# Modulated layer with convolution, gated recurrence and product-key expert lookup

A Trainium2 kernel in Tile, and a series of changes to it. Each change is traced through the code, then its result is given.

The kernel runs one layer over 640 tokens in five tiles of 128: modulated layer norm, a gated convolution branch and a bidirectional gated linear recurrence, an output projection, and a product-key expert layer. Most large matmuls split each operand into a high and a low F32R part and sum three products into a PSUM bank, with weights streamed through the three-slot `wraw` tag and the two-slot `whi` and `wlo` tags. Routing in `query` picks 16 experts per head; tiles 0 and 1 fetch expert rows by indirect DMA in the generator `gather_gen`, while the other three tiles run all 128 blocks of experts densely with routing weights kept in `g_d`. SBUF pools are opened and closed by phase, with `rout` and `rp` on the right side, and the build places each pool against those open at that time. Semaphores come from the recorded reads and writes of each tile, and a slot is reused once its earlier tile has been read for the last time.

## The inputs

The reference program's inputs, by name, type and shape:

~~~text
x_prompt: float32 [1, 128, 2048]
x_sample: float32 [1, 512, 2048]
state_rglru: float32 [1, 1, 2, 1024]
c: float32 [1, 2048]
c_ctx: float32 [2048]
w_ada: float32 [1, 2048, 12288]
b_ada: float32 [1, 12288]
w_in: float32 [1, 2048, 4096]
conv_w: float32 [1, 31, 1024]
conv_b: float32 [1, 1024]
conv_ln_g: float32 [1, 1024]
conv_ln_b: float32 [1, 1024]
lru_conv_w: float32 [1, 4, 1024]
lru_conv_b: float32 [1, 1024]
lru_wa: float32 [1, 2, 16, 64, 64]
lru_ba: float32 [1, 2, 1024]
lru_wx: float32 [1, 2, 16, 64, 64]
lru_bx: float32 [1, 2, 1024]
lru_lam: float32 [1, 2, 1024]
w_out: float32 [1, 2048, 2048]
ln1_g: float32 [1, 2048]
ln1_b: float32 [1, 2048]
w_query: float32 [1, 2048, 2048]
sub_keys: float32 [1, 8, 2, 128, 128]
peer_u: float32 [1, 16384, 2048]
peer_v: float32 [1, 16384, 2048]
ln2_g: float32 [1, 2048]
ln2_b: float32 [1, 2048]
~~~

## The kernel

This version passes the check below.

~~~python
from contextlib import ExitStack
import concourse.bass as bass
import concourse.tile as tile
from concourse import mybir
from concourse._compat import with_exitstack
F32 = mybir.dt.float32
F32R = mybir.dt.float32r
U32 = mybir.dt.uint32
AF = mybir.ActivationFunctionType
ALU = mybir.AluOpType
AX = mybir.AxisListType
D = 2048
KT = 16
NB_TOK = 256
NA_TOK = 384
NT = 5
GAP = 143
W = 655
ALPHA = 2.0 ** 0.25
EPS = 1e-6
PSUM = bass.MemoryType.PSUM
DRAM = bass.MemoryType.DRAM
P_CONVW, P_CONVB, P_CLG, P_CLB, P_LCW, P_LCB, P_BA, P_BX, P_LAM, P_H0 = 0, 31, 32, 33, 34, 38, 39, 41, 43, 45
NPAR = 47
@with_exitstack
def layer_kernel(ctx: ExitStack, tc: tile.TileContext, i: dict, y_p: bass.AP, y_s: bass.AP, st_o: bass.AP):
    nc = tc.nc
    V, S, G, T, Q = nc.vector, nc.scalar, nc.gpsimd, nc.tensor, nc.sync
    def pool(stack, name, bufs=1, **kw):
        return stack.enter_context(tc.tile_pool(name=name, bufs=bufs, **kw))
    dram = pool(ctx, "dram", space=DRAM)
    x1_d = [dram.tile([128, D], F32, name=f"x1_d{t}") for t in range(NT)]
    u2_d = [dram.tile([128, D], F32, name=f"u2_d{t}") for t in range(NT)]
    g_d = [dram.tile([128, 128, 32], F32, name=f"g_d{b}") for b in range(12)]
    mod_d = {s: dram.tile([2, D], F32, name=f"mod_d{s}") for s in (2, 3, 4, 5)}
    const = pool(ctx, "const")
    ident = const.tile([128, 128], F32, name="ident")
    iota = const.tile([128, 128], F32, name="iota")
    Q.dma_start(ident, i["consts"][:, 0:128])
    Q.dma_start(iota, i["consts"][:, 128:256])
    par = const.tile([128, 8, NPAR], F32, name="par")
    Q.dma_start(par, i["par"])
    neghalf = const.tile([128, 1], F32, name="neghalf")
    V.memset(neghalf, -0.5)
    ones = const.tile([128, 128], F32, name="ones")
    V.memset(ones, 1.0 / 1024.0)
    sp4 = const.tile([128, 8, 2], F32, name="sp4")
    sp8n = const.tile([128, 8, 2], F32, name="sp8n")
    hla = pool(ctx, "hla", 2)
    w_p = pool(ctx, "w", 2)
    def split(raw, eng=None):
        n = raw.shape[1:]
        hi = w_p.tile([128, *n], F32R, name="whi", tag="whi")
        lo = w_p.tile([128, *n], F32R, name="wlo", tag="wlo")
        S.copy(hi, raw)
        (eng or V).tensor_tensor(lo, raw, hi.bitcast(F32), op=ALU.subtract)
        return hi, lo
    def load_w(src):
        raw = w_p.tile([128, *src.shape[1:]], F32, name="wraw", tag="wraw", bufs=3)
        Q.dma_start(raw, src)
        return raw
    def mm3(out, ah, al, bh, bl, first, last):
        T.matmul(out, ah, bh, start=first, stop=False)
        T.matmul(out, ah, bl, start=False, stop=False)
        T.matmul(out, al, bh, start=False, stop=last)
    def rstd_of(p, mv, n):
        r = p.tile([128, n], F32, name="rstd", tag="rstd", bufs=3)
        V.tensor_scalar(r, mv, EPS, None, op0=ALU.add)
        G.tensor_tensor(r, r, neghalf.to_broadcast([128, n]), op=ALU.pow)
        return r
    def ln_stats(p, x):
        st = p.tile([128, 4, 6], F32, name="bst", tag="bst", bufs=2)
        for q in range(4):
            V.bn_stats(st[:, q, :], x[:, q * 512:(q + 1) * 512])
        mv = p.tile([128, 2], F32, name="bmv", tag="bmv", bufs=2)
        V.bn_aggr(mv, st)
        return mv[:, 0:1], rstd_of(p, mv[:, 1:2], 1)
    es_ps = ExitStack()
    ps_ada = pool(es_ps, "ps_ada", 1, space=PSUM)
    ps_mm = pool(es_ps, "ps_mm", 5, space=PSUM)
    ps_tp = pool(es_ps, "ps_tp", 2, space=PSUM)
    es_hlb = ExitStack()
    hlb = pool(es_hlb, "hlb", 2)
    es_y = ExitStack()
    ybig = pool(es_y, "ybig", 1)
    def tp_bank():
        return ps_tp.tile([128, 512], F32, name="tp", tag="tp")
    def mm_bank():
        return ps_mm.tile([128, 512], F32, name="mm", tag="mm")
    ccs = const.tile([128, KT, 2], F32, name="ccs")
    sT = const.tile([128, KT, 32], F32, name="sT")
    Q.dma_start(ccs, i["cc"])
    V.memset(sT, 0.0)
    sgc = const.tile([128, KT, 2], F32, name="sgc")
    S.activation(sgc, ccs, AF.Sigmoid)
    V.tensor_tensor(sT[:, :, 0:2], sgc, ccs, op=ALU.mult)
    modT = {s: const.tile([128, KT, 2], F32, name=f"modT{s}") for s in (0, 1)}
    def ada_piece(bank, wa, s, kt, j0, n):
        for j in range(n):
            T.matmul(
                bank[32 * (j0 + j):32 * (j0 + j) + 32, :],
                sT[:, kt, :],
                wa[:, j * 512:(j + 1) * 512],
                start=(kt == 0),
                stop=(kt == KT - 1),
                tile_position=(0, 32 * (j0 + j)),
            )
    def ada_finish(bank, s):
        ba = const.tile([128, 512], F32, name="ba", tag="ba", bufs=1)
        Q.dma_start(ba, i["b_ada"][:, s, :])
        mrow = const.tile([128, 512], F32, name="mrow", tag="mrow", bufs=1)
        V.tensor_tensor(mrow, bank, ba, op=ALU.add)
        if s in (1, 4):
            V.tensor_scalar(mrow, mrow, 1.0, None, op0=ALU.add)
        if s in (0, 1):
            tp = tp_bank()
            for b in range(4):
                T.transpose(tp[:, b * 128:(b + 1) * 128], mrow[:, b * 128:(b + 1) * 128], ident)
            V.tensor_copy(
                modT[s].rearrange("p (j b) g -> p b j g", b=4),
                tp.rearrange("p (b j r) -> p b j r", b=4, j=4)[:, :, :, 0:2],
            )
        else:
            for j in range(4):
                Q.dma_start(mod_d[s][:, j * 512:(j + 1) * 512], mrow[32 * j:32 * j + 2, :])
    w_ada = i["w_ada"]
    def ada_gen(s, p, wide):
        bank = ps_ada.tile([128, 512], F32, name="adab", tag="adab")
        for kt in range(KT):
            for h in range(0, 2048, wide):
                wa = p.tile([128, wide], F32, name="wa", tag="wa")
                Q.dma_start(wa, w_ada[kt * 128:(kt + 1) * 128, s * 2048 + h:s * 2048 + h + wide])
                ada_piece(bank, wa, s, kt, h // 512, wide // 512)
                yield
        ada_finish(bank, s)
        yield
    uhi_b = hlb.tile([128, KT, NB_TOK], F32R, name="uhi_b", tag="hlb")
    ulo_b = hlb.tile([128, KT, NB_TOK], F32R, name="ulo_b", tag="hlb")
    uhi_a = hla.tile([128, KT, NA_TOK], F32R, name="uhi_a", tag="hla")
    ulo_a = hla.tile([128, KT, NA_TOK], F32R, name="ulo_a", tag="hla")
    with ExitStack() as es:
        adp = pool(es, "ada0", 4)
        xp = pool(es, "xp", 2)
        xnT = ybig.tile([128, KT, 640], F32, name="xnT", tag="ybig")
        for t in range(NT):
            x = xp.tile([128, D], F32, name="x", tag="x")
            if t == 0:
                Q.dma_start(x, i["x_prompt"][0])
            else:
                Q.dma_start(x, i["x_sample"][0, (t - 1) * 128:t * 128])
                er = xp.tile([128, 1024], F32, name="er", tag="er", bufs=1)
                ec = xp.tile([128, 1024], F32, name="ec", tag="ec", bufs=1)
                for h in range(2):
                    Q.dma_start(er[h * 64:(h + 1) * 64], i["er"][2 * (t - 1) + h:2 * (t - 1) + h + 1].broadcast_to([64, 1024]))
                    if t == 1:
                        Q.dma_start(ec[h * 64:(h + 1) * 64], i["ec"])
                if t == 1:
                    ec_keep = ec
                V.tensor_tensor(x[:, 0:1024], x[:, 0:1024], er, op=ALU.add)
                V.tensor_tensor(x[:, 1024:2048], x[:, 1024:2048], ec_keep, op=ALU.add)
            mu, rs = ln_stats(xp, x)
            xn = x
            V.tensor_scalar(xn, x, mu, rs, op0=ALU.subtract, op1=ALU.mult)
            for q in range(4):
                tp = tp_bank()
                for b in range(4):
                    k = 4 * q + b
                    T.transpose(tp[:, b * 128:(b + 1) * 128], xn[:, k * 128:(k + 1) * 128], ident)
                S.copy(xnT[:, 4 * q:4 * q + 4, t * 128:(t + 1) * 128], tp.rearrange("p (b n) -> p b n", b=4))
        for s in (1, 0):
            for _ in ada_gen(s, adp, 1024):
                pass
        sc, sh = modT[1], modT[0]
        for k in range(KT):
            V.tensor_scalar(xnT[:, k, 0:128], xnT[:, k, 0:128], sc[:, k, 0:1], sh[:, k, 0:1], op0=ALU.mult, op1=ALU.add)
            V.tensor_scalar(xnT[:, k, 128:640], xnT[:, k, 128:640], sc[:, k, 1:2], sh[:, k, 1:2], op0=ALU.mult, op1=ALU.add)
            S.copy(uhi_b[:, k, :], xnT[:, k, 0:256])
            S.copy(uhi_a[:, k, :], xnT[:, k, 256:640])
            V.tensor_tensor(ulo_b[:, k, :], xnT[:, k, 0:256], uhi_b[:, k, :].bitcast(F32), op=ALU.subtract)
            V.tensor_tensor(ulo_a[:, k, :], xnT[:, k, 256:640], uhi_a[:, k, :].bitcast(F32), op=ALU.subtract)
    def proj(src, mt, hl):
        hi_b, lo_b, hi_a, lo_a = hl
        pb, pa = mm_bank(), mm_bank()
        for half in range(2):
            raw = load_w(src[mt, :, half * 8:half * 8 + 8, :])
            wh, wl = split(raw, G)
            for kk in range(8):
                k = half * 8 + kk
                f, l = k == 0, k == KT - 1
                a_h, a_l = wh[:, kk, :], wl[:, kk, :]
                ob, oa = pb[:, 0:NB_TOK], pa[:, 0:NA_TOK]
                T.matmul(ob, a_h, hi_b[:, k, :], start=f, stop=False)
                T.matmul(oa, a_h, hi_a[:, k, :], start=f, stop=False)
                T.matmul(ob, a_h, lo_b[:, k, :], start=False, stop=False)
                T.matmul(oa, a_h, lo_a[:, k, :], start=False, stop=False)
                T.matmul(ob, a_l, hi_b[:, k, :], start=False, stop=l)
                T.matmul(oa, a_l, hi_a[:, k, :], start=False, stop=l)
        return pb[:, 0:NB_TOK], pa[:, 0:NA_TOK]
    def gapped(ap, off):
        b = ap[:, off:off + 2 * GAP].rearrange("p (a n) -> p a n", n=GAP)[:, :, 0:128]
        a = ap[:, off + GAP + 128:off + GAP + 512]
        return b, a
    def two(ap):
        return ap.rearrange("p (a n) -> p a n", n=128)
    with ExitStack() as es:
        ada_p = pool(es, "ada1", 2)
        tmp = pool(es, "tmp", 12)
        wgp = pool(es, "wgp", 2)
        ybuf = ybig.tile([128, KT, W], F32, name="ybuf", tag="ybig")
        ns = const.tile([128, 16], F32, name="ns")
        def tt(name):
            return tmp.tile([128, 688], F32, name=name, tag="tmp")
        adas = [g for s in (2, 4, 3, 5) for g in [ada_gen(s, ada_p, 1024)]]
        def ada_step(n):
            for _ in range(n):
                while adas:
                    try:
                        next(adas[0])
                        break
                    except StopIteration:
                        adas.pop(0)
        lam = par[:, :, P_LAM:P_LAM + 2]
        sm = [const.tile([128, 8, 2], F32, name=f"sm{n}") for n in range(4)]
        V.tensor_scalar(sm[0], lam, -1.0, None, op0=ALU.mult)
        V.tensor_tensor(sm[1], lam, sm[0], op=ALU.min)
        S.activation(sm[1], sm[1], AF.Exp)
        V.tensor_scalar(sm[2], sm[1], 2.0, None, op0=ALU.add)
        V.reciprocal(sm[2], sm[2])
        V.tensor_tensor(sm[1], sm[1], sm[2], op=ALU.mult)
        V.tensor_tensor(sm[2], sm[1], sm[1], op=ALU.mult)
        V.memset(sm[3], 1.0 / 19.0)
        for n in range(8, -1, -1):
            V.tensor_tensor(sm[3], sm[3], sm[2], op=ALU.mult)
            V.tensor_scalar(sm[3], sm[3], 1.0 / (2 * n + 1), None, op0=ALU.add)
        V.tensor_tensor(sm[3], sm[3], sm[1], op=ALU.mult)
        V.tensor_scalar(sm[0], sm[0], 0.0, 4.0, op0=ALU.max, op1=ALU.mult)
        V.scalar_tensor_tensor(sp4, sm[3], 8.0, sm[0], op0=ALU.mult, op1=ALU.add)
        V.tensor_scalar(sp8n, sp4, -2.0, None, op0=ALU.mult)
        u1 = (uhi_b, ulo_b, uhi_a, ulo_a)
        for c in range(8):
            pb, pa = proj(i["w_in"], 8 + c, u1)
            ada_step(4)
            sg = tt("sg")
            S.activation(sg[:, 0:256], pb, AF.Sigmoid)
            S.activation(sg[:, 256:640], pa, AF.Sigmoid)
            pb, pa = proj(i["w_in"], c, u1)
            ada_step(4)
            z = tt("z")
            zb, za = gapped(z, 15)
            V.tensor_tensor(zb, two(pb), two(sg[:, 0:256]), op=ALU.mult)
            V.tensor_tensor(za, pa, sg[:, 256:640], op=ALU.mult)
            G.memset(z[:, 0:15], 0.0)
            G.memset(z[:, 143:158], 0.0)
            G.memset(z[:, 670:685], 0.0)
            co = ybuf[:, c, :]
            V.tensor_scalar(co, z[:, 0:W], par[:, c, 0:1], par[:, c, P_CONVB:P_CONVB + 1], op0=ALU.mult, op1=ALU.add)
            for k in range(1, 31):
                V.scalar_tensor_tensor(co, z[:, k:k + W], par[:, c, k:k + 1], co, op0=ALU.mult, op1=ALU.add)
        halves = ((0, 328), (328, 327))
        def ch_sum(src):
            banks = [tp_bank(), tp_bank()]
            for c in range(8):
                for b, (o, n) in zip(banks, halves):
                    T.matmul(b[:, 0:n], ones, src(c)[:, o:o + n], start=(c == 0), stop=(c == 7))
            return banks
        def conv_norm():
            banks = ch_sum(lambda c: ybuf[:, c, :])
            for c in range(8):
                for b, (o, n) in zip(banks, halves):
                    V.tensor_tensor(ybuf[:, c, o:o + n], ybuf[:, c, o:o + n], b[:, 0:n], op=ALU.subtract)
            def sq(c):
                s = tt("sq")
                S.activation(s[:, 0:W], ybuf[:, c, :], AF.Square)
                return s
            sqs = {}
            def src(c):
                if c not in sqs:
                    sqs[c] = sq(c)
                return sqs[c]
            banks = ch_sum(src)
            v, r, h = tt("v"), tt("r"), tt("h")
            for b, (o, n) in zip(banks, halves):
                V.tensor_scalar(v[:, o:o + n], b[:, 0:n], EPS, None, op0=ALU.add)
            v, r, h = v[:, 0:W], r[:, 0:W], h[:, 0:W]
            S.activation(r, v, AF.Sqrt)
            V.reciprocal(r, r)
            V.tensor_tensor(h, r, r, op=ALU.mult)
            V.scalar_tensor_tensor(h, h, -0.5, v, op0=ALU.mult, op1=ALU.mult)
            V.scalar_tensor_tensor(r, h, 1.5, r, op0=ALU.add, op1=ALU.mult)
            for c in range(8):
                co = ybuf[:, c, :]
                g, b = par[:, c, P_CLG:P_CLG + 1], par[:, c, P_CLB:P_CLB + 1]
                V.tensor_tensor(co, co, r, op=ALU.mult)
                s = tt("s")
                S.activation(s[:, 0:W], co, AF.Sigmoid, scale=g, bias=b)
                V.tensor_scalar(co, co, g, b, op0=ALU.mult, op1=ALU.add)
                V.tensor_tensor(co, co, s[:, 0:W], op=ALU.mult)
        for c in range(8):
            pb, pa = proj(i["w_in"], 24 + c, u1)
            ada_step(4)
            wg = wgp.tile([128, 4, 128], F32, name="wg", tag="wg")
            Q.dma_start(wg, i["wg"][:, c])
            rx = tt("rx")
            rb, ra = gapped(rx, 2)
            S.copy(rb, two(pb))
            S.copy(ra, pa)
            G.memset(rx[:, 0:2], 0.0)
            G.memset(rx[:, 130:145], 0.0)
            G.memset(rx[:, 657:658], 0.0)
            xr = tt("xr")
            xr = xr[:, 0:W]
            lw = lambda k: par[:, c, P_LCW + k:P_LCW + k + 1]
            V.tensor_scalar(xr, rx[:, 0:W], lw(0), par[:, c, P_LCB:P_LCB + 1], op0=ALU.mult, op1=ALU.add)
            for k in range(1, 4):
                V.scalar_tensor_tensor(xr, rx[:, k:k + W], lw(k), xr, op0=ALU.mult, op1=ALU.add)
            pb, pa = proj(i["w_in"], 16 + c, u1)
            ada_step(4)
            tg = tt("tg")
            gb, ga = gapped(tg, 0)
            S.activation(gb, two(pb), AF.Gelu_apprx_tanh)
            S.activation(ga, pa, AF.Gelu_apprx_tanh)
            gates = []
            for d in range(2):
                for m, pb_ in ((0, P_BA), (1, P_BX)):
                    g = tt("gate")
                    for o, n in halves:
                        tp = tp_bank()
                        T.matmul(tp[:, 0:n], wg[:, 2 * d + m, :], xr[:, o:o + n], start=True, stop=True)
                        S.activation(g[:, o:o + n], tp[:, 0:n], AF.Sigmoid, bias=par[:, c, pb_ + d:pb_ + d + 1])
                    gates.append(g[:, 0:W])
            ths = []
            for d in range(2):
                th = tt("th")[:, 0:W]
                S.activation(th, gates[2 * d], AF.Tanh, scale=sp4[:, c, d:d + 1])
                ths.append(th)
            for d in range(2):
                S.activation(gates[2 * d], gates[2 * d], AF.Exp, scale=sp8n[:, c, d:d + 1])
            sqs_ = []
            for d in range(2):
                sq = tt("sq")[:, 0:W]
                S.activation(sq, ths[d], AF.Sqrt)
                sqs_.append(sq)
            hs = []
            for d in range(2):
                e0, ix, th, sq = gates[2 * d], gates[2 * d + 1], ths[d], sqs_[d]
                V.tensor_scalar(e0, e0, 0.5, 0.5, op0=ALU.mult, op1=ALU.add)
                V.scalar_tensor_tensor(th, th, 1.0, e0, op0=ALU.add, op1=ALU.mult)
                V.scalar_tensor_tensor(th, th, -2.0, e0, op0=ALU.add, op1=ALU.mult)
                G.tensor_tensor(ix, ix, xr, op=ALU.mult)
                V.tensor_tensor(sq, sq, th, op=ALU.mult)
                V.tensor_scalar(th, th, -2.0, -1.0, op0=ALU.mult, op1=ALU.add)
                V.scalar_tensor_tensor(ix, sq, -2.0, ix, op0=ALU.mult, op1=ALU.mult)
                h0 = par[:, c, P_H0 + d:P_H0 + d + 1]
                if d == 0:
                    V.tensor_tensor_scan(sq[:, 0:128], th[:, 0:128], ix[:, 0:128], 0.0, ALU.mult, ALU.add)
                    V.tensor_tensor_scan(sq[:, GAP:W], th[:, GAP:W], ix[:, GAP:W], h0, ALU.mult, ALU.add)
                    V.tensor_copy(ns[:, c:c + 1], sq[:, 127:128])
                else:
                    V.tensor_tensor_scan(sq[:, 127::-1], th[:, 127::-1], ix[:, 127::-1], 0.0, ALU.mult, ALU.add)
                    V.tensor_tensor_scan(sq[:, W - 1:GAP - 1:-1], th[:, W - 1:GAP - 1:-1], ix[:, W - 1:GAP - 1:-1], h0, ALU.mult, ALU.add)
                    V.tensor_copy(ns[:, 8 + c:9 + c], sq[:, 0:1])
                hs.append(sq)
            yr = ybuf[:, 8 + c, :]
            for o, n in ((0, 128), (GAP, 512)):
                G.tensor_tensor(hs[0][:, o:o + n], hs[0][:, o:o + n], hs[1][:, o:o + n], op=ALU.add)
                V.tensor_tensor(yr[:, o:o + n], hs[0][:, o:o + n], tg[:, o:o + n], op=ALU.mult)
            if c == 0:
                conv_norm()
        ada_step(1000)
        tp = tp_bank()
        T.transpose(tp[0:16, 0:128], ns, ident)
        nso = const.tile([16, 128], F32, name="nso")
        V.tensor_copy(nso, tp[0:16, 0:128])
        Q.dma_start(st_o.rearrange("a b d (c p) -> (a b d c) p", p=128), nso)
        yhi_b = hlb.tile([128, KT, NB_TOK], F32R, name="yhi_b", tag="hlb")
        ylo_b = hlb.tile([128, KT, NB_TOK], F32R, name="ylo_b", tag="hlb")
        yhi_a = hla.tile([128, KT, NA_TOK], F32R, name="yhi_a", tag="hla")
        ylo_a = hla.tile([128, KT, NA_TOK], F32R, name="ylo_a", tag="hla")
        for k in range(KT):
            yb, ya = (ybuf[:, k, 0:2 * GAP].rearrange("p (a n) -> p a n", n=GAP)[:, :, 0:128], ybuf[:, k, GAP + 128:W])
            S.copy(two(yhi_b[:, k, :]), yb)
            S.copy(yhi_a[:, k, :], ya)
            V.tensor_tensor(two(ylo_b[:, k, :]), yb, two(yhi_b[:, k, :].bitcast(F32)), op=ALU.subtract)
            V.tensor_tensor(ylo_a[:, k, :], ya, yhi_a[:, k, :].bitcast(F32), op=ALU.subtract)
    es_y.close()
    es_c = ExitStack()
    cp = pool(es_c, "cp", 1)
    rout = pool(ctx, "rout", 1, side="right")
    ids = rout.tile([128, 2, 128], U32, name="ids")
    gts = rout.tile([128, NT, 128], F32, name="gts")
    ij = rout.tile([128, 3, 2, 128], F32, name="ij")
    es_r = ExitStack()
    rp = pool(es_r, "rp", 1, side="right")
    x1 = [cp.tile([128, D], F32, name=f"x1_{t}") for t in range(NT)]
    def load_x(t):
        if t == 0:
            Q.dma_start(x1[0], i["x_prompt"][0])
            return
        Q.dma_start(x1[t], i["x_sample"][0, (t - 1) * 128:t * 128])
        for n, c0 in (("er", 0), ("ec", 1024)):
            e = cp.tile([128, 1024], F32, name="bc", tag="bc", bufs=4)
            for h in range(2):
                hs = slice(h * 64, (h + 1) * 64)
                Q.dma_start(e[hs], i["ec"] if n == "ec" else i["er"][2 * (t - 1) + h:2 * (t - 1) + h + 1].broadcast_to([64, 1024]))
            G.tensor_tensor(x1[t][:, c0:c0 + 1024], x1[t][:, c0:c0 + 1024], e, op=ALU.add)
    rr = [0]
    def alt(pattern):
        rr[0] += 1
        return pattern[rr[0] % len(pattern)]
    def w_out(yh, yl, ts, pattern):
        for ng in range(4):
            cs = slice(ng * 512, (ng + 1) * 512)
            g1b = {}
            for g in sorted({min(t, 1) for t in ts}):
                g1b[g] = cp.tile([128, 512], F32, name="g1b", tag="g1b", bufs=2)
                Q.dma_start(g1b[g], mod_d[2][g:g + 1, cs].broadcast_to([128, 512]))
            banks = [mm_bank() for _ in ts]
            for kq in range(8):
                raw = load_w(i["w_out"][kq * 256:(kq + 1) * 256, cs].rearrange("(k p) n -> p k n", p=128))
                wh, wl = split(raw, alt(pattern))
                for kk in range(2):
                    k = 2 * kq + kk
                    for n in range(len(ts)):
                        sl = slice(n * 128, (n + 1) * 128)
                        mm3(banks[n], yh[:, k, sl], yl[:, k, sl], wh[:, kk, :], wl[:, kk, :], k == 0, k == KT - 1)
            for n, t in enumerate(ts):
                if ng == 0:
                    load_x(t)
                tm = cp.tile([128, 512], F32, name="tm", tag="tm", bufs=2)
                V.tensor_tensor(tm, banks[n], g1b[min(t, 1)], op=ALU.mult)
                V.scalar_tensor_tensor(x1[t][:, cs], x1[t][:, cs], ALPHA, tm, op0=ALU.mult, op1=ALU.add)
    def norm(p, x):
        mu, rs = ln_stats(p, x)
        nm = p.tile([128, 1], F32, name="nm", tag="nm", bufs=2)
        V.tensor_scalar(nm, mu, rs, -1.0, op0=ALU.mult, op1=ALU.mult)
        S.activation(x, x, AF.Identity, scale=rs, bias=nm)
    def affine(x, g, b):
        for h in range(2):
            cs = slice(h * 1024, (h + 1) * 1024)
            gt_ = cp.tile([128, 1024], F32, name="bc", tag="bc", bufs=4)
            Q.dma_start(gt_, g[:, cs].broadcast_to([128, 1024]))
            bt_ = cp.tile([128, 1024], F32, name="bc", tag="bc", bufs=4)
            Q.dma_start(bt_, b[:, cs].broadcast_to([128, 1024]))
            V.tensor_tensor(x[:, cs], x[:, cs], gt_, op=ALU.mult)
            V.tensor_tensor(x[:, cs], x[:, cs], bt_, op=ALU.add)
    def norm_pair(ts, hi, lo):
        for n, t in enumerate(ts):
            xx, g = x1[t], min(t, 1)
            norm(cp, xx)
            affine(xx, i["ln1_g"], i["ln1_b"])
            Q.dma_start(x1_d[t], xx)
            norm(cp, xx)
            affine(xx, mod_d[4][g:g + 1, :], mod_d[3][g:g + 1, :])
            if t < 2:
                Q.dma_start(u2_d[t], xx)
            for q in range(4):
                tp = tp_bank()
                for b in range(4):
                    k = 4 * q + b
                    T.transpose(tp[:, b * 128:(b + 1) * 128], xx[:, k * 128:(k + 1) * 128], ident)
                dst = (slice(None), slice(4 * q, 4 * q + 4), slice(n * 128, (n + 1) * 128))
                src = tp.rearrange("p (b n) -> p b n", b=4)
                S.copy(hi[dst], src)
                V.tensor_tensor(lo[dst], src, hi[dst].bitcast(F32), op=ALU.subtract)
    def top16(vals, idx, src, n):
        V.max(vals[:, 0:8], src)
        V.max_index(idx[:, 0:8], vals[:, 0:8], src)
        s2 = rp.tile([128, 128], F32, name="s2", tag="s2", bufs=1)
        V.match_replace(s2[:, 0:n], vals[:, 0:8], src, -3.0e38)
        V.max(vals[:, 8:16], s2[:, 0:n])
        V.max_index(idx[:, 8:16], vals[:, 8:16], s2[:, 0:n])
    def query(uh, ul, ts, pattern, tick):
        nt = len(ts)
        N = nt * 128
        def rt(shape, name, dt=F32, bufs=2):
            return rp.tile([128, *shape], dt, name=name, tag=name, bufs=bufs)
        for h in range(8):
            kT = rt([2, 128], "kT")
            Q.dma_start(kT, i["keysT"][:, 2 * h:2 * h + 2, :])
            tv, ti = rt([3, 2, 16], "tv"), rt([3, 2, 16], "ti", U32)
            for p in range(2):
                m = 2 * h + p
                bank = mm_bank()
                for half in range(2):
                    raw = load_w(i["w_query"][m, :, half * 8:half * 8 + 8, :])
                    wh, wl = split(raw, alt(pattern))
                    for kk in range(8):
                        k = half * 8 + kk
                        mm3(bank[:, 0:N], wh[:, kk, :], wl[:, kk, :], uh[:, k, :], ul[:, k, :], k == 0, k == KT - 1)
                qT = rt([NA_TOK], "qT")
                S.copy(qT[:, 0:N], bank[:, 0:N])
                tp = tp_bank()
                for n in range(nt):
                    T.matmul(tp[:, n * 128:(n + 1) * 128], qT[:, n * 128:(n + 1) * 128], kT[:, p, :], start=True, stop=True)
                s = rt([NA_TOK], "s")
                S.copy(s[:, 0:N], tp[:, 0:N])
                for n in range(nt):
                    top16(tv[:, n, p, :], ti[:, n, p, :], s[:, n * 128:(n + 1) * 128], 128)
                tick()
            cand = rt([3, 112], "cand", bufs=1)
            for c0, a0, na, nb in ((0, 0, 4, 16), (64, 4, 12, 4)):
                V.tensor_tensor(
                    cand[:, 0:nt, c0:c0 + na * nb].rearrange("p t (a b) -> p t a b", a=na),
                    tv[:, 0:nt, 0, a0:a0 + na].unsqueeze(3).to_broadcast([128, nt, na, nb]),
                    tv[:, 0:nt, 1, 0:nb].unsqueeze(2).to_broadcast([128, nt, na, nb]), op=ALU.add)
            tsv, tsp = rt([3, 16], "tsv"), rt([3, 16], "tsp", U32)
            for n in range(nt):
                top16(tsv[:, n, :], tsp[:, n, :], cand[:, n, :], 112)
            tsv, tsp = tsv[:, 0:nt, :], tsp[:, 0:nt, :]
            e = rt([3, 16], "e")[:, 0:nt, :]
            V.tensor_tensor(e, tsv, tsv[:, :, 0:1].to_broadcast([128, nt, 16]), op=ALU.subtract)
            S.activation(e, e, AF.Exp)
            z = rt([3], "z")[:, 0:nt]
            V.tensor_reduce(z, e, axis=AX.X, op=ALU.add)
            V.reciprocal(z, z)
            hk = slice(16 * h, 16 * h + 16)
            V.tensor_tensor(gts[:, ts[0]:ts[-1] + 1, hk], e, z.unsqueeze(2).to_broadcast([128, nt, 16]), op=ALU.mult)
            pu = rt([4, 3, 16], "pu", U32, bufs=1)[:, :, 0:nt, :]
            pf = rt([4, 3, 16], "pf", bufs=1)[:, :, 0:nt, :]
            V.tensor_scalar(pu[:, 0], tsp, 4, None, op0=ALU.logical_shift_right)
            V.tensor_scalar(pu[:, 1], tsp, 15, None, op0=ALU.bitwise_and)
            V.tensor_scalar(pu[:, 2], tsp, 2, None, op0=ALU.logical_shift_right)
            V.tensor_scalar(pu[:, 3], tsp, 3, None, op0=ALU.bitwise_and)
            for x in range(4):
                V.tensor_copy(pf[:, x], pu[:, x])
            V.tensor_scalar(pf[:, 2], pf[:, 2], -12.0, None, op0=ALU.add)
            msk = rt([3, 16], "msk")[:, 0:nt, :]
            V.tensor_scalar(msk, pf[:, 0], 4.0, None, op0=ALU.is_ge)
            for x in range(2):
                V.tensor_tensor(pf[:, 2 + x], pf[:, 2 + x], pf[:, x], op=ALU.subtract)
                V.tensor_tensor(pf[:, 2 + x], pf[:, 2 + x], msk, op=ALU.mult)
                V.tensor_tensor(pf[:, x], pf[:, x], pf[:, 2 + x], op=ALU.add)
            tif = rt([3, 2, 16], "tif", bufs=1)[:, 0:nt]
            V.tensor_copy(tif, ti[:, 0:nt])
            rs = []
            for p in range(2):
                oh = rt([3, 16, 16], "oh", bufs=1)[:, 0:nt]
                full = [128, nt, 16, 16]
                V.tensor_tensor(oh, pf[:, p].unsqueeze(3).to_broadcast(full),
                                iota[:, 0:16].unsqueeze(1).unsqueeze(1).to_broadcast(full), op=ALU.is_equal)
                V.tensor_tensor(oh, oh, tif[:, :, p, :].unsqueeze(2).to_broadcast(full), op=ALU.mult)
                if ts[0] == 0:
                    r = rt([3, 16], "r")[:, 0:nt, :]
                else:
                    r = ij[:, :, p, hk]
                V.tensor_reduce(r, oh, axis=AX.X, op=ALU.add)
                rs.append(r)
            if ts[0] == 0:
                V.scalar_tensor_tensor(rs[0], rs[0], 128.0, rs[1], op0=ALU.mult, op1=ALU.add)
                V.tensor_copy(ids[:, :, hk], rs[0])
    TB, TA = (0, 1), (2, 3, 4)
    w_out(yhi_b, ylo_b, TB, (G, V))
    u2hi_b = hlb.tile([128, KT, NB_TOK], F32R, name="u2hi_b", tag="hlb")
    u2lo_b = hlb.tile([128, KT, NB_TOK], F32R, name="u2lo_b", tag="hlb")
    norm_pair(TB, u2hi_b, u2lo_b)
    w_out(yhi_a, ylo_a, TA, (G, G, V))
    u2hi_a = hla.tile([128, KT, NA_TOK], F32R, name="u2hi_a", tag="hla")
    u2lo_a = hla.tile([128, KT, NA_TOK], F32R, name="u2lo_a", tag="hla")
    norm_pair(TA, u2hi_a, u2lo_a)
    query(u2hi_b, u2lo_b, TB, (G, V), lambda: None)
    es_c.close()
    es_hlb.close()
    gp = pool(ctx, "gp", 1)
    def row_tile(name):
        return gp.tile([128, D], F32, name=name, tag="rows", bufs=3)
    def final(t, acc):
        def bc(src, name):
            r = row_tile(name)
            Q.dma_start(r, src.broadcast_to([128, D]))
            return r
        g2b = bc(mod_d[5][min(t, 1):min(t, 1) + 1, :], "g2b")
        x1t = row_tile("x1t")
        Q.dma_start(x1t, x1_d[t])
        V.tensor_tensor(acc, acc, g2b, op=ALU.mult)
        V.scalar_tensor_tensor(acc, x1t, ALPHA, acc, op0=ALU.mult, op1=ALU.add)
        mu, rs = ln_stats(gp, acc)
        V.tensor_scalar(acc, acc, mu, rs, op0=ALU.subtract, op1=ALU.mult)
        V.tensor_tensor(acc, acc, bc(i["ln2_g"], "lg2"), op=ALU.mult)
        V.tensor_tensor(acc, acc, bc(i["ln2_b"], "lb2"), op=ALU.add)
        Q.dma_start(y_p[0] if t == 0 else y_s[0, (t - 1) * 128:t * 128], acc)
    NBLK = 16
    def gather_gen():
        def gather(src, t, p):
            r = row_tile("rows")
            G.indirect_dma_start(out=r, out_offset=None, in_=src, in_offset=bass.IndirectOffsetOnAxis(ap=ids[:, t, p:p + 1], axis=0))
            return r
        ctxs = {}
        def tile_ctx(t):
            if t not in ctxs:
                u = gp.tile([128, D], F32, name="urow", tag="urow", bufs=1)
                Q.dma_start(u, u2_d[t])
                acc = gp.tile([128, D], F32, name="gacc", tag="gacc", bufs=1)
                coef = gp.tile([128, 128], F32, name="coef", tag="coef", bufs=2)
                dots = gp.tile([128, 128], F32, name="dots", tag="dots", bufs=2)
                ctxs[t] = (u, acc, coef, dots)
            return ctxs[t]
        def ustep(t, p):
            u, _, coef, dots = tile_ctx(t)
            r = gather(i["peer_u"], t, p)
            V.scalar_tensor_tensor(r, r, 1.0, u, op0=ALU.mult, op1=ALU.mult, accum_out=dots[:, p:p + 1])
            if p % NBLK == NBLK - 1:
                sl = slice(p + 1 - NBLK, p + 1)
                S.activation(coef[:, sl], dots[:, sl], AF.Gelu_apprx_tanh)
                V.tensor_tensor(coef[:, sl], coef[:, sl], gts[:, t, sl], op=ALU.mult)
        def vstep(t, p):
            _, acc, coef, _ = tile_ctx(t)
            r = gather(i["peer_v"], t, p)
            if p == 0:
                V.tensor_scalar(acc, r, coef[:, 0:1], None, op0=ALU.mult)
            else:
                V.scalar_tensor_tensor(acc, r, coef[:, p:p + 1], acc, op0=ALU.mult, op1=ALU.add)
            if p == 127:
                final(t, acc)
        seq = [(t, p) for t in range(2) for p in range(128)]
        for n in range(len(seq) + NBLK):
            if n < len(seq):
                ustep(*seq[n])
                yield
            if n >= NBLK:
                vstep(*seq[n - NBLK])
                yield
    gg = gather_gen()
    def gsteps(n):
        for _ in range(n):
            next(gg, None)
    query(u2hi_a, u2lo_a, TA, (G,), lambda: gsteps(2))
    es_r.close()
    es_ps.close()
    NS = 48
    ahead = []
    gep = pool(ctx, "gep", 3)
    ps_s = pool(ctx, "ps_s", 2, space=PSUM)
    def s_stage(e):
        sps = ps_s.tile([128, NA_TOK], F32, name="sps", tag="sps")
        for half in range(2):
            raw = load_w(i["peer_uT"][e, :, half * 8:half * 8 + 8, :])
            wh, wl = split(raw)
            for kk in range(8):
                k = half * 8 + kk
                T.matmul(sps, wh[:, kk, :], u2hi_a[:, k, :], start=(k == 0), stop=False)
                T.matmul(sps, wh[:, kk, :], u2lo_a[:, k, :], start=False, stop=False)
                T.matmul(sps, wl[:, kk, :], u2hi_a[:, k, :], start=False, stop=(k == KT - 1))
        ge = gep.tile([128, NA_TOK], F32, name="ge", tag="ge")
        S.activation(ge, sps, AF.Gelu_apprx_tanh)
        return ge
    with ExitStack() as es:
        sp_ = pool(es, "gst", 2)
        ps_t = pool(es, "ps_t", 1, space=PSUM)
        ps_g = pool(es, "ps_g", 4, space=PSUM)
        for td in range(3):
            tp = ps_t.tile([128, 512], F32, name="tpg", tag="tpg")
            T.transpose(tp[:, 0:128], ij[:, td, 0, :], ident)
            T.transpose(tp[:, 128:256], ij[:, td, 1, :], ident)
            T.transpose(tp[:, 256:384], gts[:, td + 2, :], ident)
            ijgT = sp_.tile([128, 3, 128], F32, name="ijgT", tag="ijgT")
            S.copy(ijgT, tp[:, 0:384].rearrange("p (a n) -> p a n", a=3))
            nij = sp_.tile([128, 2, 128], F32, name="nij", tag="nij")
            V.tensor_scalar(nij[:, 0], ijgT[:, 0], -1.0, None, op0=ALU.mult)
            V.tensor_scalar(nij[:, 1], ijgT[:, 2], -1.0, None, op0=ALU.mult)
            for tb in range(4):
                st = sp_.tile([128, 128, 32], F32, name="gst", tag="gst")
                for t4 in range(8):
                    bank = ps_g.tile([128, 4, 128], F32, name="gps", tag="gps")
                    for tt_ in range(4):
                        n = tb * 32 + t4 * 4 + tt_
                        A = sp_.tile([128, 128], F32, name="A", tag="A", bufs=3)
                        B = sp_.tile([128, 128], F32, name="B", tag="B", bufs=3)
                        if n % 3:
                            S.activation(A, iota, AF.Abs, bias=nij[:, 0, n:n + 1])
                            S.activation(A, A, AF.Relu, scale=nij[:, 1, n:n + 1], bias=ijgT[:, 2, n:n + 1])
                        else:
                            V.tensor_scalar(A, iota, ijgT[:, 0, n:n + 1], ijgT[:, 2, n:n + 1], op0=ALU.is_equal, op1=ALU.mult)
                        V.tensor_scalar(B, iota, ijgT[:, 1, n:n + 1], None, op0=ALU.is_equal)
                        T.matmul(bank[:, tt_, :], B, A, start=True, stop=True)
                    S.copy(st[:, :, t4 * 4:t4 * 4 + 4], bank.rearrange("p t i -> p i t"))
                    gsteps(1)
                    if t4 % 2 == 1 and len(ahead) < NS:
                        e = len(ahead)
                        ge = s_stage(e)
                        d_ = dram.tile([128, NA_TOK], F32, name=f"ge_d{e}")
                        Q.dma_start(d_, ge)
                        ahead.append(d_)
                Q.dma_start(g_d[td * 4 + tb], st)
    with ExitStack() as es:
        dp = pool(es, "dp", 1)
        ps_v = pool(es, "ps_v", 6, space=PSUM)
        vacc = dp.tile([128, 3, D], F32, name="vacc")
        CI = 8
        for q in range(128 // CI):
            wt = []
            for ii in range(CI):
                e = q * CI + ii
                if ii % 4 == 0:
                    gt = dp.tile([128, 4, 12, 32], F32, name="gt", tag="gt", bufs=2)
                    for b in range(12):
                        Q.dma_start(gt[:, :, b, :], g_d[b][:, e:e + 4, :])
                if e < NS:
                    ge = gep.tile([128, NA_TOK], F32, name="ge", tag="ge")
                    Q.dma_start(ge, ahead[e])
                else:
                    ge = s_stage(e)
                V.tensor_tensor(ge, ge, gt[:, ii % 4].rearrange("p b t -> p (b t)"), op=ALU.mult)
                eh = dp.tile([128, NA_TOK], F32R, name="eh", tag="eh", bufs=CI + 1)
                el = dp.tile([128, NA_TOK], F32R, name="el", tag="el", bufs=CI + 1)
                S.copy(eh, ge)
                V.tensor_tensor(el, ge, eh.bitcast(F32), op=ALU.subtract)
                wt.append((eh, el))
                gsteps(1 if e < NS else 2)
            for cb in range(4):
                cs = slice(cb * 512, (cb + 1) * 512)
                banks = [ps_v.tile([128, 512], F32, name="vps", tag="vps") for _ in range(3)]
                for i2 in range(CI // 2):
                    e = q * CI + 2 * i2
                    raw = load_w(i["peer_v"][e * 128:(e + 2) * 128, cs].rearrange("(i p) n -> p i n", p=128))
                    vh, vl = split(raw, G)
                    for x in range(2):
                        ii = 2 * i2 + x
                        eh, el = wt[ii]
                        for t in range(3):
                            sl = slice(t * 128, (t + 1) * 128)
                            mm3(banks[t], eh[:, sl], el[:, sl], vh[:, x, :], vl[:, x, :], ii == 0, ii == CI - 1)
                for t in range(3):
                    if q == 0:
                        S.copy(vacc[:, t, cs], banks[t])
                    else:
                        V.tensor_tensor(vacc[:, t, cs], vacc[:, t, cs], banks[t], op=ALU.add)
                gsteps(1 if e < NS else 3)
        gsteps(10000)
        for t in range(3):
            final(t + 2, vacc[:, t, :])
def _arrays(inp):
    import numpy as np
    a = {}
    f = lambda k: np.asarray(inp[k])
    a["x_prompt"], a["x_sample"] = f("x_prompt"), f("x_sample")
    a["cc"] = np.stack([f("c_ctx").reshape(KT, 128), f("c").reshape(KT, 128)], -1).transpose(1, 0, 2)
    a["w_ada"] = f("w_ada")[0]
    ba = f("b_ada").reshape(6, 4, 512)
    bp = np.zeros((4, 32, 6, 512), np.float32)
    for g in range(2):
        bp[:, g] = ba.transpose(1, 0, 2)
    a["b_ada"] = bp.reshape(128, 6, 512)
    a["w_in"] = f("w_in")[0].reshape(KT, 128, 32, 128).transpose(2, 1, 0, 3)
    a["w_out"] = f("w_out")[0]
    a["w_query"] = f("w_query")[0].reshape(KT, 128, 16, 128).transpose(2, 1, 0, 3)
    a["keysT"] = f("sub_keys")[0].reshape(16, 128, 128).transpose(2, 0, 1)
    rows = [f("conv_w")[0], f("conv_b"), f("conv_ln_g"), f("conv_ln_b"), f("lru_conv_w")[0], f("lru_conv_b"),
            f("lru_ba")[0], f("lru_bx")[0], f("lru_lam")[0], f("state_rglru").reshape(2, 1024)]
    a["par"] = np.concatenate(rows, 0).reshape(NPAR, 8, 128).transpose(2, 1, 0)
    wg = np.zeros((2, 64, 8, 2, 2, 2, 64), np.float32)
    for m, k in enumerate(("lru_wa", "lru_wx")):
        w = f(k)[0].reshape(2, 8, 2, 64, 64)
        for b in range(2):
            wg[b, :, :, :, m, b, :] = w[:, :, b].transpose(2, 1, 0, 3)
    a["wg"] = wg.reshape(128, 8, 4, 128)
    a["peer_u"], a["peer_v"] = f("peer_u")[0], f("peer_v")[0]
    a["peer_uT"] = a["peer_u"].reshape(128, 128, KT, 128).transpose(0, 3, 2, 1)
    for k in ("ln1_g", "ln1_b", "ln2_g", "ln2_b"):
        a[k] = f(k)
    om = (1.0 / (10000.0 ** (np.arange(512, dtype=np.float32) / np.float32(512)))).astype(np.float32)
    for k, n in (("er", 8), ("ec", 64)):
        p = np.arange(n, dtype=np.float32)[:, None] * om
        a[k] = np.concatenate([np.sin(p), np.cos(p)], -1).astype(np.float32)
    a["consts"] = np.concatenate([np.eye(128, dtype=np.float32), np.tile(np.arange(128, dtype=np.float32), (128, 1))], 1)
    return {k: np.ascontiguousarray(v) for k, v in a.items()}
_OUTS = {"y_prompt": (1, 128, 2048), "y_sample": (1, 512, 2048), "new_state": (1, 1, 2, 1024)}
def _program(arrays):
    import concourse.bacc as _bacc
    nc = _bacc.Bacc("TRN2", target_bir_lowering=False, num_devices=1)
    aps = {k: nc.dram_tensor("in_" + k, a.shape, mybir.dt.from_np(a.dtype), kind="ExternalInput").ap() for k, a in arrays.items()}
    outs = [nc.dram_tensor(k, s, F32, kind="ExternalOutput").ap() for k, s in _OUTS.items()]
    with tile.TileContext(nc) as tc:
        layer_kernel(tc, aps, *outs)
    return nc
def kernel(**inputs):
    from concourse.bass_utils import run_bass_kernel_spmd as _run
    arrays = _arrays(inputs)
    nc = _program(arrays)
    r = _run(nc, [{"in_" + k: a for k, a in arrays.items()}], core_ids=[0])
    return tuple(r.results[0][k] for k in _OUTS)
~~~

## The check

Each version is built for the chip and then run in the instruction-level simulator with its race detector on. The run must end, and the outputs must be finite and agree with the reference within bounds. A version can fail by a data race (a PSUM bank conflict among them), a semaphore race, a deadlock, NaN or inf, wrong values, a read of memory that it has not written, or a refusal by the build. The simulator fills memory that was never written with NaN and refuses most reads of bytes that still belong to an earlier tile. Tile gives a tile its slot at its first write; tiles of one tag take their slots in the order in which the code first writes them, while other ready work may be reordered; a deadlock over slots is found when the kernel is built.

## Change 1, to the kernel above

~~~diff
--- before.py
+++ after.py
@@ -442,7 +442,7 @@
             bt_ = cp.tile([128, 1024], F32, name="bc", tag="bc", bufs=4)
             Q.dma_start(bt_, b[:, cs].broadcast_to([128, 1024]))
             V.tensor_tensor(x[:, cs], x[:, cs], gt_, op=ALU.mult)
-            V.tensor_tensor(x[:, cs], x[:, cs], bt_, op=ALU.add)
+            G.tensor_tensor(x[:, cs], x[:, cs], bt_, op=ALU.add)
     def norm_pair(ts, hi, lo):
         for n, t in enumerate(ts):
             xx, g = x1[t], min(t, 1)
@@ -465,7 +465,7 @@
     def top16(vals, idx, src, n):
         V.max(vals[:, 0:8], src)
         V.max_index(idx[:, 0:8], vals[:, 0:8], src)
-        s2 = rp.tile([128, 128], F32, name="s2", tag="s2", bufs=1)
+        s2 = rp.tile([128, 128], F32, name="s2", tag="s2", bufs=2)
         V.match_replace(s2[:, 0:n], vals[:, 0:8], src, -3.0e38)
         V.max(vals[:, 8:16], s2[:, 0:n])
         V.max_index(idx[:, 8:16], vals[:, 8:16], s2[:, 0:n])
@@ -497,7 +497,7 @@
                 for n in range(nt):
                     top16(tv[:, n, p, :], ti[:, n, p, :], s[:, n * 128:(n + 1) * 128], 128)
                 tick()
-            cand = rt([3, 112], "cand", bufs=1)
+            cand = rt([3, 112], "cand")
             for c0, a0, na, nb in ((0, 0, 4, 16), (64, 4, 12, 4)):
                 V.tensor_tensor(
                     cand[:, 0:nt, c0:c0 + na * nb].rearrange("p t (a b) -> p t a b", a=na),
@@ -694,18 +694,24 @@
                     gt = dp.tile([128, 4, 12, 32], F32, name="gt", tag="gt", bufs=2)
                     for b in range(12):
                         Q.dma_start(gt[:, :, b, :], g_d[b][:, e:e + 4, :])
-                if e < NS:
-                    ge = gep.tile([128, NA_TOK], F32, name="ge", tag="ge")
-                    Q.dma_start(ge, ahead[e])
-                else:
-                    ge = s_stage(e)
+                sps = ps_s.tile([128, NA_TOK], F32, name="sps", tag="sps")
+                for half in range(2):
+                    raw = load_w(i["peer_uT"][e, :, half * 8:half * 8 + 8, :])
+                    wh, wl = split(raw)
+                    for kk in range(8):
+                        k = half * 8 + kk
+                        T.matmul(sps, wh[:, kk, :], u2hi_a[:, k, :], start=(k == 0), stop=False)
+                        T.matmul(sps, wh[:, kk, :], u2lo_a[:, k, :], start=False, stop=False)
+                        T.matmul(sps, wl[:, kk, :], u2hi_a[:, k, :], start=False, stop=(k == KT - 1))
+                ge = dp.tile([128, NA_TOK], F32, name="ge", tag="ge", bufs=2)
+                S.activation(ge, sps, AF.Gelu_apprx_tanh)
                 V.tensor_tensor(ge, ge, gt[:, ii % 4].rearrange("p b t -> p (b t)"), op=ALU.mult)
                 eh = dp.tile([128, NA_TOK], F32R, name="eh", tag="eh", bufs=CI + 1)
                 el = dp.tile([128, NA_TOK], F32R, name="el", tag="el", bufs=CI + 1)
                 S.copy(eh, ge)
                 V.tensor_tensor(el, ge, eh.bitcast(F32), op=ALU.subtract)
                 wt.append((eh, el))
-                gsteps(1 if e < NS else 2)
+                gsteps(2)
             for cb in range(4):
                 cs = slice(cb * 512, (cb + 1) * 512)
                 banks = [ps_v.tile([128, 512], F32, name="vps", tag="vps") for _ in range(3)]
@@ -724,7 +730,7 @@
                         S.copy(vacc[:, t, cs], banks[t])
                     else:
                         V.tensor_tensor(vacc[:, t, cs], vacc[:, t, cs], banks[t], op=ALU.add)
-                gsteps(1 if e < NS else 3)
+                gsteps(CI // 2)
         gsteps(10000)
         for t in range(3):
             final(t + 2, vacc[:, t, :])
~~~

It moves the `bt_` addition in `affine` to GpSimd, gives `s2` and `cand` two buffers each, and computes every `ge` of the last phase in place into a `dp` tile, with new `gsteps` counts. Two things are to be checked: whether the enlarged `rp` fits in SBUF beside `cp`, `hlb`, `hla` and `w`, and whether `dp` with its two `ge` slots fits beside the pools then open.

`rp` is opened while `const`, `hla`, `w`, `hlb`, `cp` and `rout` are open; `es_c.close()` and `es_hlb.close()` stand after the first `query` call. Per partition, with small tiles rounded up to 32 bytes, those six take 10.44, 48, 28, 32, 64.4 and 6.5 KiB, 189.34 together. The tags of `rp` took 18,560 bytes. A second `s2` slot adds 512 and a second `cand` slot adds 3 * 112 * 4 = 1,344, so `rp` asks for 20,416 bytes, 19.94 KiB. The sum is 209.28 KiB. The Trainium skill's page "SBUF — State Buffer" leaves 208 of the 224 KiB after the descriptor scratch, so `rp` has no room.

`dp` with two 1,536-byte `ge` slots is 66 KiB, beside 139.78 KiB for `const`, `hla`, `w`, `rout`, `gp` and `gep`. That makes 205.78 KiB and fits. The GpSimd addition touches only SBUF tiles of `cp` and is ordered by its data. Neither saves the version, because `rp` cannot be placed.

Verdict: the build refuses it.

Result: the version was refused by the build.

~~~text
ValueError: Not enough space for pool "rp" with 19.9375 kb per partition, max_allocated=0 in MemoryType.SB. There was 18.5 kb per partition left
  Pool allocated at kernel.py:30
  line 784, in kernel: nc = _program(arrays)
  line 779, in _program: layer_kernel(tc, aps, *outs)
~~~

## Change 2, to the kernel above

~~~diff
--- before.py
+++ after.py
@@ -530,7 +530,7 @@
                 V.tensor_tensor(pf[:, 2 + x], pf[:, 2 + x], pf[:, x], op=ALU.subtract)
                 V.tensor_tensor(pf[:, 2 + x], pf[:, 2 + x], msk, op=ALU.mult)
                 V.tensor_tensor(pf[:, x], pf[:, x], pf[:, 2 + x], op=ALU.add)
-            tif = rt([3, 2, 16], "tif", bufs=1)[:, 0:nt]
+            tif = rt([3, 2, 16], "tif")[:, 0:nt]
             V.tensor_copy(tif, ti[:, 0:nt])
             rs = []
             for p in range(2):
~~~

It raises the `tif` tile in `query` from one buffer to the default two. Two things are to be checked: whether `rp` with the second `tif` slot fits in SBUF beside the pools open during the first `query` call, and whether each head's `oh` products read the `tif` copied from that same head's `ti`.

During the first `query` call `const` holds 10.44 KiB per partition, `hla` 48, `w` 28, `hlb` 32, `cp` 64.4 and `rout` 6.5, which is 189.34 KiB. The tags of `rp` took 18,560 bytes, and a second `tif` slot adds 3 * 2 * 16 * 4 = 384, giving 18,944 bytes, 18.5 KiB. The total is 207.84 KiB. The Trainium skill's page "SBUF — State Buffer" counts 224 minus 16, or 208 KiB, as usable, so `rp` fits. In the second call `cp` and `hlb` are closed and `gp` takes 42.34 KiB, for a total of 153.78.

Within a head, `top16` fills columns 0:8 and 8:16 of `ti` for both `p` and every `n` below `nt`. `V.tensor_copy(tif, ti[:, 0:nt])` follows, and both `oh` products name the `tif` bound in that same pass. The write and its two readers are recorded on one tile, so the products wait for the copy. With two slots, head `h + 2` writes over head `h` only after those products have read it.

Verdict: it passes the check.

Result: the version passed the check.

## Change 3, on top of change 2

~~~diff
--- before.py
+++ after.py
@@ -515,8 +515,8 @@
             V.reciprocal(z, z)
             hk = slice(16 * h, 16 * h + 16)
             V.tensor_tensor(gts[:, ts[0]:ts[-1] + 1, hk], e, z.unsqueeze(2).to_broadcast([128, nt, 16]), op=ALU.mult)
-            pu = rt([4, 3, 16], "pu", U32, bufs=1)[:, :, 0:nt, :]
-            pf = rt([4, 3, 16], "pf", bufs=1)[:, :, 0:nt, :]
+            pu = rt([4, 3, 16], "pu", U32)[:, :, 0:nt, :]
+            pf = rt([4, 3, 16], "pf")[:, :, 0:nt, :]
             V.tensor_scalar(pu[:, 0], tsp, 4, None, op0=ALU.logical_shift_right)
             V.tensor_scalar(pu[:, 1], tsp, 15, None, op0=ALU.bitwise_and)
             V.tensor_scalar(pu[:, 2], tsp, 2, None, op0=ALU.logical_shift_right)
@@ -538,7 +538,7 @@
                 full = [128, nt, 16, 16]
                 V.tensor_tensor(oh, pf[:, p].unsqueeze(3).to_broadcast(full),
                                 iota[:, 0:16].unsqueeze(1).unsqueeze(1).to_broadcast(full), op=ALU.is_equal)
-                V.tensor_tensor(oh, oh, tif[:, :, p, :].unsqueeze(2).to_broadcast(full), op=ALU.mult)
+                G.tensor_tensor(oh, oh, tif[:, :, p, :].unsqueeze(2).to_broadcast(full), op=ALU.mult)
                 if ts[0] == 0:
                     r = rt([3, 16], "r")[:, 0:nt, :]
                 else:
~~~

It gives `pu` and `pf` two buffers each and moves the in-place multiplication of `oh` by `tif` from VectorE to GpSimd. Two things are to be checked: whether the GpSimd product on the single `oh` slot is ordered between the `is_equal` write and the `tensor_reduce` read, and whether `rp` with the added slots fits in SBUF beside the pools open during `query`.

`oh` is written by VectorE's `is_equal`, rewritten in place by `G.tensor_tensor`, then read by `V.tensor_reduce`. All three name the same tile, so the recorded dependencies make GpSimd wait for the first and the reduction wait for GpSimd. With one slot, the `is_equal` of `p` = 1 waits for the reduction of `p` = 0, which needs nothing later, so no circle arises. `oh` and `tif` lie in SBUF, which GpSimd can reach. The product is ordered.

`pu` and `pf` are each 4 * 3 * 16 * 4 = 768 bytes per partition. In the version it starts from, the tags of `rp` sum to 18,944 bytes, with `tif` at two slots. The two added slots bring `rp` to 20,480 bytes, 20 KiB. It is opened beside `const` 10.44, `hla` 48, `w` 28, `hlb` 32, `cp` 64.4 and `rout` 6.5 KiB, which is 189.34. The sum of 209.34 KiB passes the 208 usable in a partition, so the build cannot place `rp`.

Verdict: the build refuses it.

Result: the version was refused by the build.

~~~text
ValueError: Not enough space for pool "rp" with 20 kb per partition, max_allocated=0 in MemoryType.SB. There was 18.5 kb per partition left
  Pool allocated at kernel.py:30
  line 778, in kernel: nc = _program(arrays)
  line 773, in _program: layer_kernel(tc, aps, *outs)
~~~

## Change 4, on top of change 2

~~~diff
--- before.py
+++ after.py
@@ -465,7 +465,7 @@
     def top16(vals, idx, src, n):
         V.max(vals[:, 0:8], src)
         V.max_index(idx[:, 0:8], vals[:, 0:8], src)
-        s2 = rp.tile([128, 128], F32, name="s2", tag="s2", bufs=1)
+        s2 = rp.tile([128, 128], F32, name="s2", tag="s2", bufs=2)
         V.match_replace(s2[:, 0:n], vals[:, 0:8], src, -3.0e38)
         V.max(vals[:, 8:16], s2[:, 0:n])
         V.max_index(idx[:, 8:16], vals[:, 8:16], s2[:, 0:n])
@@ -497,7 +497,7 @@
                 for n in range(nt):
                     top16(tv[:, n, p, :], ti[:, n, p, :], s[:, n * 128:(n + 1) * 128], 128)
                 tick()
-            cand = rt([3, 112], "cand", bufs=1)
+            cand = rt([3, 112], "cand")
             for c0, a0, na, nb in ((0, 0, 4, 16), (64, 4, 12, 4)):
                 V.tensor_tensor(
                     cand[:, 0:nt, c0:c0 + na * nb].rearrange("p t (a b) -> p t a b", a=na),
@@ -515,8 +515,8 @@
             V.reciprocal(z, z)
             hk = slice(16 * h, 16 * h + 16)
             V.tensor_tensor(gts[:, ts[0]:ts[-1] + 1, hk], e, z.unsqueeze(2).to_broadcast([128, nt, 16]), op=ALU.mult)
-            pu = rt([4, 3, 16], "pu", U32, bufs=1)[:, :, 0:nt, :]
-            pf = rt([4, 3, 16], "pf", bufs=1)[:, :, 0:nt, :]
+            pu = rt([4, 3, 16], "pu", U32)[:, :, 0:nt, :]
+            pf = rt([4, 3, 16], "pf")[:, :, 0:nt, :]
             V.tensor_scalar(pu[:, 0], tsp, 4, None, op0=ALU.logical_shift_right)
             V.tensor_scalar(pu[:, 1], tsp, 15, None, op0=ALU.bitwise_and)
             V.tensor_scalar(pu[:, 2], tsp, 2, None, op0=ALU.logical_shift_right)
~~~

It gives `s2`, `cand`, `pu` and `pf` in the routing code two buffers each instead of one. Two things are to be checked: whether `rp` with all four added slots fits in SBUF beside `cp`, `hlb`, `hla`, `w` and `rout`, and whether every column of `s2` and `cand` that `top16` reads is written in the slot then in use.

In the version it starts from, the tags of `rp` sum to 18,944 bytes per partition, with `tif` already at two slots. The added slots are `s2` 512, `cand` 3 * 112 * 4 = 1,344, and `pu` and `pf` 768 each, together 3,392. `rp` then asks for 22,336 bytes, 21.81 KiB. `cp` takes 64.4 KiB, of which 40 is the five `x1` tiles, and with `hlb` 32, `hla` 48, `w` 28, `rout` 6.5 and `const` 10.44 the open pools hold 189.34. The sum is 211.16 KiB against 208 usable, so placing `rp` fails.

The contents would be complete. `V.match_replace` writes `s2[:, 0:n]`, and both later reads use exactly `s2[:, 0:n]`. The two passes over `cand` write columns 0 to 63 (4 * 16) and 64 to 111 (12 * 4) for every tile below `nt`, and `top16` reads those 112 columns of the same tile. No unwritten column is read in either slot, but the build stops at the space for `rp`.

Verdict: the build refuses it.

Result: the version was refused by the build.

~~~text
ValueError: Not enough space for pool "rp" with 21.8125 kb per partition, max_allocated=0 in MemoryType.SB. There was 18.5 kb per partition left
  Pool allocated at kernel.py:30
  line 778, in kernel: nc = _program(arrays)
  line 773, in _program: layer_kernel(tc, aps, *outs)
~~~
